# A change to a kernel

A Trainium2 kernel in raw Bass. Each change is traced through the code before it is run; then its result is given, and at the end why.

## The inputs

From the reference program:

~~~python
D_MODEL = 1024
BATCH = 1
SEQ = 512
DEPTH = 1
DEC_BATCH = 8
DEC_SEQ = 8
PAST_LEN = 4096
PAGE_SIZE = 128
RET_HEADS = 4
RET_DK = 128
RET_DV = 128
GLA_HEADS = 4
GLA_DK = 64
GLA_DV = 128
GLA_GATE_RANK = 16
GLA_GATE_NORM = 16.0
CHUNK = 64
ROPE_BASE = 10000.0
N_EXPERTS = 64
TOP_K = 8
N_GROUPS = 8
TOPK_GROUPS = 4
EXPERT_FF = 256
SHARED_FF = 256
ROUTED_SCALE = 2.5
MOE_BLOCK = 128
EPS = 1e-6
RET_QK_W = RET_HEADS * RET_DK
RET_V_W = RET_HEADS * RET_DV
GLA_QK_W = GLA_HEADS * GLA_DK
GLA_V_W = GLA_HEADS * GLA_DV
MIX_W = RET_V_W + GLA_V_W
IN_WIDTHS = (RET_QK_W, RET_QK_W, RET_V_W, RET_V_W,
             GLA_QK_W, GLA_QK_W, GLA_V_W, GLA_V_W, GLA_GATE_RANK)
IN_W = sum(IN_WIDTHS)
IN_SPLITS = tuple(int(s) for s in np.cumsum(IN_WIDTHS)[:-1])
kernel_name = "hybrid_retention_gla_moe_step"
_drawn_inputs = setup_inputs
def setup_inputs(seed: int = 0) -> dict:
    key = jax.random.key(seed)
    ks = jax.random.split(key, 32)
    f32 = jnp.float32
    def nrm(k, shape, scale):
        return jax.random.normal(k, shape, f32) * scale
    L = DEPTH
    D = D_MODEL
    return {
        "x_prompt": nrm(ks[0], (BATCH, SEQ, D), 1.0),
        "x_sample": nrm(ks[1], (DEC_BATCH, DEC_SEQ, D), 1.0),
        "state_ret": nrm(ks[2], (L, DEC_BATCH, RET_HEADS, RET_DK, RET_DV), 0.5),
        "state_gla": nrm(ks[3], (L, DEC_BATCH, GLA_HEADS, GLA_DK, GLA_DV), 1.0),
        "c_prompt": nrm(ks[4], (BATCH, D), 1.0),
        "c_sample": nrm(ks[5], (DEC_BATCH, D), 1.0),
        "w_ada": nrm(ks[6], (L, D, 6 * D), 0.2 * D ** -0.5),
        "b_ada": nrm(ks[7], (L, 6 * D), 0.02),
        "norm_pre_mix": 1.0 + nrm(ks[8], (L, D), 0.05),
        "norm_post_mix": 1.0 + nrm(ks[9], (L, D), 0.05),
        "norm_pre_ffn": 1.0 + nrm(ks[10], (L, D), 0.05),
        "norm_post_ffn": 1.0 + nrm(ks[11], (L, D), 0.05),
        "w_in": nrm(ks[12], (L, D, IN_W), D ** -0.5),
        "gla_gate_up": nrm(ks[13], (L, GLA_GATE_RANK, GLA_QK_W), GLA_GATE_RANK ** -0.5),
        "gla_gate_bias": nrm(ks[14], (L, GLA_QK_W), 0.1),
        "ret_norm_w": 1.0 + nrm(ks[15], (L, RET_HEADS, RET_DV), 0.05),
        "ret_norm_b": nrm(ks[16], (L, RET_HEADS, RET_DV), 0.02),
        "gla_norm_w": 1.0 + nrm(ks[17], (L, GLA_HEADS, GLA_DV), 0.05),
        "w_out": nrm(ks[18], (L, MIX_W, D), MIX_W ** -0.5),
        "w_router": nrm(ks[19], (L, D, N_EXPERTS), D ** -0.5),
        "router_bias": nrm(ks[20], (L, N_EXPERTS), 0.01),
        "w_exp_gate": nrm(ks[21], (L, N_EXPERTS, D, EXPERT_FF), D ** -0.5),
        "w_exp_up": nrm(ks[22], (L, N_EXPERTS, D, EXPERT_FF), D ** -0.5),
        "w_exp_down": nrm(ks[23], (L, N_EXPERTS, EXPERT_FF, D), EXPERT_FF ** -0.5),
        "w_sh_gate": nrm(ks[24], (L, D, SHARED_FF), D ** -0.5),
        "w_sh_up": nrm(ks[25], (L, D, SHARED_FF), D ** -0.5),
        "w_sh_down": nrm(ks[26], (L, SHARED_FF, D), SHARED_FF ** -0.5),
    }
def setup_inputs(seed=0):
    import zlib
    import numpy as np
    out = dict(_drawn_inputs(seed))
    spreads = {}
    factors = {'norm_post_mix': 6.328,
     'norm_pre_ffn': 2.808,
     'norm_post_ffn': 8.0,
     'ret_norm_w': 6.888,
     'ret_norm_b': 8.0,
     'gla_norm_w': 5.802}
    for name, (base, spread) in spreads.items():
        noise = np.random.default_rng([zlib.crc32(name.encode()), seed]).standard_normal(out[name].shape)
        drawn = base * np.exp(spread * noise) if base else spread * noise
        out[name] = jnp.asarray(drawn.astype(out[name].dtype))
    for name, factor in factors.items():
        out[name] = (out[name] * factor).astype(out[name].dtype)
    return out
~~~

## The kernel

This version passes the check below. Parts that the changes do not touch are left out, as marked.

~~~python
import concourse.bass as bass
from concourse import mybir
from concourse.alu_op_type import AluOpType as ALU
from contextlib import ExitStack
import numpy as np
F32 = mybir.dt.float32
F32R = mybir.dt.float32r
I32 = mybir.dt.int32
U32 = mybir.dt.uint32
ACT = mybir.ActivationFunctionType
AX = mybir.AxisListType
P = 128
D = 1024
KT = D // P
SEQ, SB, SS = 512, 8, 8
NS = SB * SS
N = SEQ + NS
PT = SEQ // P
NT = PT + 1
ROWS = [P] * PT + [NS]
H, DK, GK, DV, RANK = 4, 128, 64, 128, 16
HP = H // 2
CH = 64
NCH = SEQ // CH
RET_W, GK_W = H * DK, H * GK
C_RQ, C_RK, C_RV, C_RG = 0, RET_W, 2 * RET_W, 3 * RET_W
C_GQ = 4 * RET_W
C_GK = C_GQ + GK_W
C_GV = C_GK + GK_W
C_GG = C_GV + RET_W
C_GA = C_GG + RET_W
IN_W = C_GA + RANK
C_GO = C_GQ
E, G, TOPK, TOPG, FF = 64, 8, 8, 4, 256
FK = FF // P
EPS = 1e-6
SCALE = 2.5
PAST = 4096
NCOND = 1 + SB
GAMMA = [1.0 - 2.0 ** (-5.0 - h) for h in range(H)]
EMPTY = 8192.0
FAR = 1.0e6
T = 104
MAXC = -(-N // T)
MAX_BLOCKS = E + N * TOPK // T
MIN_BLOCKS = -(-N * TOPK // T)
ECOL = E + 1
U = 4
RING = 2
AHEAD = 4
GATHER_AHEAD = 3
_consts = {}
_width = 0
def _col(name, n):
    global _width
    _consts[name] = (_width, n)
    _width += n
for _n, _w in [("ident", P), ("ones", P), ("before", P), ("maskg", P), ("gmid", P), ("gcum", P), ("gend", P),
               ("gmid_s", NS), ("gcum_s", NS), ("gend_s", NS), ("maskg_s", NS), ("chunk", 2), ("chunk_s", SB),
               ("dret", H * SEQ), ("dret_s", H * NS), ("cos", NT * 64), ("sin", NT * 64), ("kpow", NT * H),
               ("qpow_s", H * NS), ("seq_cols", SB * NS), ("seq_rows", SB), ("selp", P), ("sels", NS),
               ("upto", E), ("count", P), ("tok", NT), ("tok8", NT)]:
    _col(_n, _w)
CONST_W = _width
MOD0 = CONST_W
PROJ0 = MOD0 + 6 * D
WORK0 = PROJ0 + NT * IN_W
HT0 = WORK0 + 10752
ST0 = HT0 + KT * N
ARENA_W = ST0 + 6 * D
RING_AT = [WORK0, ST0]
W_COLS = (2 * KT * FF, FK * D)
def _constants():
    a = np.zeros((P, CONST_W), np.float32)
    def put(name, v):
        v = np.asarray(v, np.float32)
        v = v.reshape(v.shape[0], -1)
        o, n = _consts[name]
        assert v.shape[1] == n, (name, v.shape, n)
        a[:v.shape[0], o:o + n] = v
# ... lines 81 to 84 left out
    def gates(size, chunk, suffix):
        j, t = np.arange(size)[:, None], np.arange(size)[None, :]
        same = j // chunk == t // chunk
        mid = t // chunk * chunk + chunk // 2 - 1
        cum = same & (j <= t)
        put("gcum" + suffix, cum / 16.0)
        put("gmid" + suffix, (cum.astype(float) - (same & (j <= mid))) / 16.0)
        put("gend" + suffix, (same & (j > t)) / 16.0)
        put("maskg" + suffix, cum)
        put("chunk" + suffix, (j // chunk == np.arange(size // chunk)[None, :]) / 16.0)
# ... lines 95 to 104 left out
    pos = np.concatenate([np.arange(SEQ), np.tile(PAST + np.arange(SS), SB), np.zeros(P - NS)]).astype(np.float32)
# ... lines 106 to 120 left out
    put("sels", (np.arange(NCOND)[:, None] == 1 + np.arange(NS)[None, :] // SS))
    put("upto", np.arange(E)[:, None] <= np.arange(E)[None, :])
    put("count", np.broadcast_to(i[None, :], (P, P)))
    tok = np.arange(NT)[None, :] * P + i[:, None]
    put("tok", tok - EMPTY)
    put("tok8", tok * TOPK - 1 - EMPTY)
    return a
def hybrid_step(nc, x_prompt, x_sample, state_ret, state_gla, c_prompt, c_sample, w_ada, b_ada, norm_pre_mix,
                norm_post_mix, norm_pre_ffn, norm_post_ffn, w_in, gla_gate_up, gla_gate_bias, ret_norm_w,
                ret_norm_b, gla_norm_w, w_out, w_router, router_bias, w_exp_gate, w_exp_up, w_exp_down, w_sh_gate,
                w_sh_up, w_sh_down, consts, y_prompt, y_sample, ret_p, gla_p, ret_s, gla_s, mod_rows, h2_rows, expert_rows):
    ctx = ExitStack()
    with ctx:
        def sb(name, shape, dt=F32):
            return ctx.enter_context(nc.sbuf_tensor(name, shape, dt))
        def sem(name):
            return ctx.enter_context(nc.semaphore(name))
        def over_arena(name, at, shape):
            with nc.sbuf_tensor(name + "_from", [P, at], F32), nc.sbuf_tensor(name, shape, F32R) as t:
                return t
        GW = 300
        NG = IN_W // GW
# ... lines 143 to 150 left out
        arena = ctx.enter_context(nc.sbuf_tensor("arena", [P, ARENA_W], F32))
        def region(at, *dims, rows=P, start=0):
            n = int(np.prod(dims))
            v = arena[start:start + rows, at:at + n]
            if len(dims) == 2:
                return v.rearrange("p (a b) -> p a b", a=dims[0])
            if len(dims) == 3:
                return v.rearrange("p (a b c) -> p a b c", a=dims[0], b=dims[1])
            if len(dims) == 4:
                return v.rearrange("p (a b c d) -> p a b c d", a=dims[0], b=dims[1], c=dims[2])
            return v
        def K(name, rows=P):
            o, n = _consts[name]
            return arena[0:rows, o:o + n]
# ... lines 165 to 177 left out
        ss = sb("ss", [P, 4, NT])
        rstd = sb("rstd", [P, 4, NT])
# ... lines 180 to 194 left out
        PR_OFF = [0, 512, 896, 1152]
# ... lines 196 to 216 left out
        shared = region(PROJ0 + 5 * D, NT, D)
        bcg2 = region(PROJ0 + 10 * D, 2, D)
# ... lines 219 to 228 left out
        def small(*dims, rows=P):
            at = small_at[0]
            small_at[0] += int(np.prod(dims))
            assert small_at[0] <= _consts["dret"][0] + H * SEQ
            return region(at, *dims, rows=rows)
# ... lines 234 to 250 left out
        y_rows = region(HT0, 2, D)
        sh_act = region(WORK0 + 6144, NT, FF)
        sh_silu = region(WORK0 + 6144 + NT * FF, 2, FF)
        sh_actT = region(WORK0 + 6144 + (NT + 2) * FF, NT, FK, P)
        info = sb("info", [P, 2, NT * 3])
        slot_info_kept = sb("slot_info_kept", [P, 3 * (MAX_BLOCKS + U)])
        token_idx = sb("token_idx", [P, U], I32)
        row_idx = sb("row_idx", [P, U], I32)
        slot_w = sb("slot_w", [P, U])
        y_buf = [region(WORK0, TOPK, D), region(HT0, TOPK, D)]
        out_buf = region(MOD0, 2, D)
        sq2 = region(MOD0 + 2 * D, D)
        ps = ctx.enter_context(nc.psum_tensor("ps", [P, 8, 512], F32))
        s_const = sem("consts_in")
        s_cond = sem("cond_in")
        s_rows = sem("rows_in")
        s_small = sem("small_in")
# ... lines 268 to 368 left out
        s_sye = sem("shared_ready")
# ... lines 370 to 389 left out
        s_ys = [sem(f"y_rows_out{b}") for b in range(U)]
        s_tick = sem("rows_scattered")
        s_free = sem("y_rows_free")
        s_wt = sem("slot_weight_and_row_ready")
        s_pulse = sem("gpsimd_pulse")
        s_sq = sem("head_squares_ready")
        s_rowtile = sem("row_tile_changed")
        s_hw = sem("head_weights_in")
        s_yb = [sem("y_again0"), sem("y_again1")]
        s_add = sem("combined")
        s_q3 = sem("ffn_square_sum")
        s_r3 = sem("ffn_rstd")
        s_fin = sem("out_ready")
        s_out = sem("outputs_stored")
        GS_BANK, GO_BANK = (5, 0), (7, 1)
        block = ctx.enter_context(nc.Block())
        def tok_rows(a_prompt, a_sample, t):
            return a_prompt[0, t * P:(t + 1) * P, :] if t < PT else a_sample.rearrange("b s d -> (b s) d")
        def last_turn(eng):
            return eng.value_load(tab[0:1, 3, 0:1], min_val=-(-MIN_BLOCKS // U) - 1, max_val=-(-MAX_BLOCKS // U) - 1)
        @block.sync
        def _(sp):
# ... lines 412 to 420 left out
            with sp.Fori(1, 6) as i:
                for b in range(2):
                    sp.wait_ge(s_mod, 2 * i + b - 1)
                    sp.dma_start(w_ada_buf[:, b], ada[:, :, bass.ds((2 * i + b) * 512, 512)]).then_inc(s_wada[b], 16)
            for t in range(2):
                sp.dma_start(x_buf[0:ROWS[t], t % 2], tok_rows(x_prompt, x_sample, t)).then_inc(s_x[t % 2], 16)
            sp.dma_start(gate_up[:, :], gla_gate_up[0]).then_inc(s_small, 16)
            sp.dma_start(gate_bias[:, :], gla_gate_bias[0:1, :].broadcast_to([P, GK_W])).then_inc(s_small, 16)
# ... lines 429 to 434 left out
            for n, at in enumerate((2, 3, 4, 5)):
                sp.dma_start(mod_rows[:, n * D:(n + 1) * D], mod[0:NCOND, at * D:(at + 1) * D]).then_inc(s_mst, 16)
            for t in range(2, NT):
                sp.wait_ge(s_h, t - 1)
                sp.dma_start(x_buf[0:ROWS[t], t % 2], tok_rows(x_prompt, x_sample, t)).then_inc(s_x[t % 2], 16)
            with sp.Fori(1, NG) as g:
                sp.wait_ge(s_wlo, g)
                sp.dma_start(w_in_buf, win[:, :, bass.ds(g * GW, GW)]).then_inc(s_win, 16)
            sp.wait_ge(s_pj, NG * NT)
            sp.dma_start(s0_ret, state_ret[0].rearrange("b h d v -> d b h v")).then_inc(s_st, 16)
# ... lines 445 to 451 left out
            sp.wait_ge(s_rste, 1)
            sp.dma_start(ret_p[0, 0].rearrange("h d v -> d h v"), ret_out).then_inc(s_out, 16)
            sp.wait_ge(s_rkve, 2 * H)
            sp.dma_start(ret_s[0].rearrange("b h d v -> d b h v"), s0_ret).then_inc(s_out, 16)
            sp.wait_ge(s_rso, H)
            sp.wait_ge(s_ro, H)
# ... lines 458 to 460 left out
            for h in range(H):
                sp.dma_start(gla_p[0, 0, h], s_gla[(h % 2) * GK:(h % 2 + 1) * GK, NCH, h // 2, :]).then_inc(s_out, 16)
            sp.wait_ge(s_gkve, 2 * H)
            for h in range(H):
                sp.dma_start(gla_s[0, :, h].rearrange("b d v -> d b v"),
                             s0_gla[(h % 2) * GK:(h % 2 + 1) * GK, :, h // 2, :]).then_inc(s_out, 16)
            sp.wait_ge(s_goe, NT)
            sp.wait_ge(s_out, 16 * (2 + 2 * H))
            sp.dma_start(w_out_buf, w_out[0].rearrange("(k p) n -> p k n", p=P)).then_inc(s_wout, 16)
            sp.dma_start(bc2[:, 0:3].rearrange("p c d -> p (c d)"), mod_rows[0:1, 0:3 * D].broadcast_to([P, 3 * D])).then_inc(s_bc2, 16)
# ... lines 471 to 473 left out
            for t in range(NT):
                if t >= 2:
                    sp.wait_ge(s_x1, t - 1)
                sp.dma_start(x_buf[0:ROWS[t], t % 2], tok_rows(x_prompt, x_sample, t)).then_inc(s_xr[t % 2], 16)
                if t == 2:
                    sp.dma_start(bcg2[:, 0], mod_rows[0:1, 3 * D:4 * D].broadcast_to([P, D])).then_inc(s_bcg, 16)
                    for b in range(SB):
                        sp.dma_start(bcg2[b * SS:(b + 1) * SS, 1],
                                     mod_rows[1 + b:2 + b, 3 * D:4 * D].broadcast_to([SS, D])).then_inc(s_bcg, 16)
            for t in range(NT):
                sp.wait_ge(s_h2, t + 1)
                sp.dma_start(h2_rows[t * P:t * P + ROWS[t], :], h2_buf[0:ROWS[t], t % 2]).then_inc(s_h2d[t % 2], 16)
            def load_block(j, b, wait):
                r = b % RING
                e = sp.value_load(tab[0:1, 2, bass.ds(j, 1)] if not isinstance(j, int) else tab[0:1, 2, j:j + 1],
                                  min_val=0, max_val=E - 1)
                if wait:
                    sp.wait_ge(s_gu, j - RING + 1)
                gate = w_exp_gate[0, bass.ds(e, 1)].rearrange("a (p k) f -> (a p) k f", k=KT)
                up = w_exp_up[0, bass.ds(e, 1)].rearrange("a (p k) f -> (a p) k f", k=KT)
                down = w_exp_down[0, bass.ds(e, 1)].rearrange("a (p k) d -> (a p) k d", k=FK)
                sp.dma_start(w_gu[r][:, 0], gate).then_inc(s_wgu[b], 16)
                sp.dma_start(w_gu[r][:, 1], up).then_inc(s_wgu[b], 16)
                if wait:
                    sp.wait_ge(s_dlo, j - RING + 1)
                sp.dma_start(w_dn[r], down).then_inc(s_wdn[b], 16)
            sp.wait_ge(s_tab, 1)
            sp.wait_ge(s_wo, NT)
            sp.wait_ge(s_h2, NT)
            for j in range(U):
                load_block(j, j, j >= RING)
            last = last_turn(sp)
            with sp.Fori(0, last) as i:
                for b in range(U):
                    load_block(i * U + (U + b), b, True)
            sp.wait_ge(s_y, last * U + U)
            sp.wait_ge(s_tick, 1)
            rows_by_tok = expert_rows.rearrange("(n k) d -> n k d", k=TOPK)
            for t in range(NT):
                if t >= 2:
                    sp.wait_ge(s_add, t - 1)
                sp.dma_start(y_buf[t % 2][0:ROWS[t]], rows_by_tok[t * P:t * P + ROWS[t]]).then_inc(s_yb[t % 2], 16)
                if t >= 1:
                    sp.wait_ge(s_fin, t)
                    sp.dma_start(tok_rows(y_prompt, y_sample, t - 1), out_buf[0:ROWS[t - 1], (t - 1) % 2]).then_inc(s_out, 16)
            sp.wait_ge(s_fin, NT)
            sp.dma_start(tok_rows(y_prompt, y_sample, NT - 1), out_buf[0:ROWS[NT - 1], (NT - 1) % 2]).then_inc(s_out, 16)
            sp.wait_ge(s_out, 16 * (2 + 2 * H + NT))
        @block.gpsimd
        def _(g):
            steps = [0]
            def step(ins):
                steps[0] += 1
                ins.then_inc(s_g, 1)
                g.wait_ge(s_g, steps[0])
            g.sem_inc(s_free, 2)
            step(g.memset(minus_half[:, :], -0.5))
            def inverse_root(out, total, cols, width, ready):
                step(g.tensor_scalar(out, total, 1.0 / width, EPS, ALU.mult, ALU.add))
                g.tensor_tensor(out, out, minus_half[0:out.shape[0], 0:cols], ALU.pow).then_inc(ready, 1)
            for t in range(NT):
                R = ROWS[t]
                g.wait_ge(s_ss, t + 1)
                inverse_root(rstd[0:R, 0, t:t + 1], ss[0:R, 0, t:t + 1], 1, D, s_rs)
            for t in range(NT):
                R = ROWS[t]
                g.wait_ge(s_nv, t + 1)
                inverse_root(head_rs[0:R, t], head_ss[0:R, t], 2 * H, DV, s_nr)
            for t in range(NT):
                R = ROWS[t]
                g.wait_ge(s_q1, t + 1)
                inverse_root(rstd[0:R, 1, t:t + 1], ss[0:R, 1, t:t + 1], 1, D, s_r1)
                g.wait_ge(s_q2, t + 1)
                inverse_root(rstd[0:R, 2, t:t + 1], ss[0:R, 2, t:t + 1], 1, D, s_r2)
            last_gather = g.to_reg(N - 1)
            last_scatter = g.to_reg(N * TOPK - 1)
            def gather(j, b, wait=True):
                g.wait_ge(s_idx, j + 1)
                if wait:
                    g.wait_ge(s_xt, j - 1)
                g.sem_inc(s_pulse, 1)
                g.indirect_dma_start(x_rows[0:T, b % 2], None, h2_rows[:, :],
                                     bass.IndirectOffsetOnAxis(token_idx[0:T, b:b + 1].bitcast(U32), 0),
                                     bounds_check=last_gather, oob_is_err=False).then_inc(s_xg[b % 2], 16)
            def scatter(j, b):
                g.wait_ge(s_ya, j + 2)
                g.wait_ge(s_yv, j + 2)
                g.sem_inc(s_pulse, 1)
                g.indirect_dma_start(expert_rows[:, :], bass.IndirectOffsetOnAxis(row_idx[0:T, b:b + 1].bitcast(U32), 0),
                                     y_rows[0:T, b % 2], None, bounds_check=last_scatter,
                                     oob_is_err=False).then_inc(s_ys[b], 16)
            g.wait_ge(s_sye, NT)
            step(g.memset(x_rows, 0.0))
            g.wait_ge(s_h2, NT)
            g.wait_ge(s_h2d[0], 48)
            g.wait_ge(s_h2d[1], 32)
            g.wait_ge(s_tab, 1)
            for j in range(GATHER_AHEAD):
                gather(j, j, j >= 2)
            def turn(i, is_last):
                for b in range(U):
                    if not is_last or b + GATHER_AHEAD < U:
                        gather(i * U + (b + GATHER_AHEAD), (b + GATHER_AHEAD) % U)
                    scatter(i * U + b, b)
                    g.wait_ge(s_ys[b], 16 * i + 16)
                    g.sem_inc(s_free, 1)
            last = last_turn(g)
            with g.Fori(0, last) as i:
                turn(i, False)
            turn(last, True)
            g.sem_inc(s_tick, 1)
            for t in range(NT):
                R = ROWS[t]
                g.wait_ge(s_q3, t + 1)
                inverse_root(rstd[0:R, 3, t:t + 1], ss[0:R, 3, t:t + 1], 1, D, s_r3)
        @block.scalar
        def _(a):
            steps = [0]
            def step(ins):
                steps[0] += 1
                ins.then_inc(s_a, 1)
                a.wait_ge(s_a, steps[0])
            def high_part(g, b):
                a.wait_ge(s_win, 16 * g + 16)
                if not (isinstance(g, int) and g < 2):
                    a.wait_ge(s_pj, g * NT - NT)
                a.activation(w_hi[b][:, :, :], w_in_buf, ACT.Copy).then_inc(s_whi, 1)
# ... lines 601 to 604 left out
            for n in range(4):
                a.wait_ge(s_bc, n + 1)
                R = P if n < 2 else NS
                a.activation(bc1[0:R, n].rearrange("p (c n) -> p c n", c=2), ps[0:R, 2 * n:2 * n + 2], ACT.Copy).then_inc(s_bc_ev, 1)
            for t in range(NT):
                R = ROWS[t]
                a.wait_ge(s_x[t % 2], 16 * (t // 2 + 1))
                if t:
                    a.wait_ge(s_ss, t)
                a.activation(square_junk[0:R], x_buf[0:R, t % 2], ACT.Square, accum_out=ss[0:R, 0, t:t + 1]).then_inc(s_ss, 1)
                if t == 0:
                    a.wait_ge(s_mst, 64)
# ... lines 617 to 623 left out
            def projected(g):
                for t in range(NT):
                    a.wait_ge(s_pj, g * NT + (t + 1))
                    a.activation(proj[0:ROWS[t], t, bass.ds(g * GW, GW)], ps[0:ROWS[t], t, 0:GW],
                                 ACT.Copy).then_inc(s_pj_ev, 1)
# ... lines 629 to 636 left out
            for t in range(NT):
                R = ROWS[t]
# ... lines 639 to 660 left out
            for t in range(NT):
                R = ROWS[t]
# ... lines 663 to 672 left out
            for t in range(NT):
                R = ROWS[t]
# ... lines 675 to 688 left out
            for t in range(NT):
                R = ROWS[t]
                step(a.activation(proj[0:R, t, C_RG:C_RG + RET_W], proj[0:R, t, C_RG:C_RG + RET_W], ACT.Silu))
                a.activation(proj[0:R, t, C_GG:C_GG + RET_W], proj[0:R, t, C_GG:C_GG + RET_W], ACT.Silu).then_inc(s_ng, 1)
            for t in range(NT):
                R = ROWS[t]
                a.wait_ge(s_nq, t + 1)
                step(a.activation(proj[0:R, t, C_RK:C_RK + RET_W], proj[0:R, t, C_RQ:C_RQ + RET_W], ACT.Square))
                a.activation(proj[0:R, t, C_RV:C_RV + RET_W], proj[0:R, t, C_GO:C_GO + RET_W], ACT.Square).then_inc(s_sq, 1)
            for t in range(NT):
                R = ROWS[t]
# ... lines 700 to 704 left out
            for t in range(NT):
                R = ROWS[t]
                a.wait_ge(s_wo, t + 1)
                a.activation(sq_junk2[0:R].rearrange("p (c n) -> p c n", c=2), ps[0:R, 2 * (t % 2):2 * (t % 2) + 2],
                             ACT.Square, accum_out=ss[0:R, 1, t:t + 1]).then_inc(s_q1, 1)
                a.wait_ge(s_q1, t + 1)
                a.wait_ge(s_x1, t + 1)
                a.activation(sq_junk2[0:R], x1[0:R, t], ACT.Square, accum_out=ss[0:R, 2, t:t + 1]).then_inc(s_q2, 1)
                a.wait_ge(s_q2, t + 1)
                for half in range(2):
# ... lines 715 to 718 left out
            for t in range(NT):
                R = ROWS[t]
                a.wait_ge(s_lg, t + 1)
                a.activation(scores[0:R, t], ps[0:R, 6 + t % 2, 0:E], ACT.Sigmoid).then_inc(s_sig, 1)
            for t in range(NT):
                R = ROWS[t]
# ... lines 725 to 728 left out
            for t in range(NT):
                R = ROWS[t]
# ... lines 731 to 733 left out
            for t in range(NT):
                R = ROWS[t]
                a.wait_ge(s_sy, t + 1)
                a.activation(shared[0:R, t].rearrange("p (c n) -> p c n", c=2), ps[0:R, 4 + 2 * (t % 2):6 + 2 * (t % 2)],
                             ACT.Copy).then_inc(s_sye, 1)
            def silu(j, b):
                a.wait_ge(s_gu, j + 1)
                a.activation(silu_g[0:T, b % 2], ps[0:T, b % 2, 0:FF], ACT.Silu).then_inc(s_si, 1)
            def x_low(j, b):
                a.wait_ge(s_xt, j + 1)
                a.activation(xT[:, b % 2, 0:4, :], ps[:, 4, 0:4 * T].rearrange("p (k r) -> p k r", k=4), ACT.Copy).then_inc(s_xta, 1)
            def down_high(j, b, turns):
                a.wait_ge(s_wdn[b % U], 16 * turns)
                if not (isinstance(j, int) and j < 1):
                    a.wait_ge(s_y, j)
                a.activation(down_hi[:, :, :], w_dn[b % RING], ACT.Copy).then_inc(s_dhi, 1)
            a.wait_ge(s_tab, 1)
            a.wait_ge(s_sye, NT)
            for j in range(2):
                x_low(j, j)
# ... lines 754 to 756 left out
            def turn(i, is_last):
                for b in range(U):
                    if not is_last or b + 1 < U:
                        silu(i * U + (b + 1), b + 1)
                    if not is_last or b + 2 < U:
                        x_low(i * U + (b + 2), b + 2)
                    a.wait_ge(s_y, i * U + (b + 1))
                    a.wait_ge(s_wt, i * (2 * U) + (2 * b + 2))
                    a.wait_ge(s_free, i * U + (b + 1))
                    a.activation(y_rows[0:T, b % 2, 0:512], ps[0:T, 2], ACT.Copy, scale=slot_w[0:T, b:b + 1]).then_inc(s_ya, 1)
                    if not is_last or b + 1 < U:
                        down_high(i * U + (b + 1), b + 1, i + ((b + 1) // U + 1))
            last = last_turn(a)
            with a.Fori(0, last) as i:
                turn(i, False)
            turn(last, True)
            for t in range(NT):
                R = ROWS[t]
                a.wait_ge(s_add, t + 1)
                a.activation(sq2[0:R], y_buf[t % 2][0:R, 0], ACT.Square, accum_out=ss[0:R, 3, t:t + 1]).then_inc(s_q3, 1)
                a.wait_ge(s_q3, t + 1)
        @block.vector
        def _(v):
            steps = [0]
            def step(ins):
                steps[0] += 1
                ins.then_inc(s_v, 1)
                v.wait_ge(s_v, steps[0])
            def mark(ins, s, k):
                ins.then_inc(s, 1)
                v.wait_ge(s, k)
            def hT_low_part(t):
                R = ROWS[t]
                for half in range(2):
                    v.wait_ge(s_hT, 2 * t + half + 1)
                    at = (slice(None), slice(4 * half, 4 * half + 4), slice(t * P, t * P + R))
                    v.tensor_tensor(hT_lo[at], ps[:, (2 * t + half) % 4].rearrange("p (k r) -> p k r", k=4)[:, :, 0:R],
                                    hT_hi[at].bitcast(F32), ALU.subtract).then_inc(s_hTl, 1)
            def low_part(g, b):
                v.wait_ge(s_whi, g + 1)
                v.tensor_tensor(w_lo[b][:, :, :], w_in_buf, w_hi[b][:, :, :].bitcast(F32), ALU.subtract).then_inc(s_wlo, 1)
# ... lines 798 to 802 left out
            with v.Fori(0, 6) as i:
                for b in range(2):
                    v.wait_ge(s_mod, 2 * i + b + 1)
                    v.tensor_tensor(mod[0:NCOND, bass.ds((2 * i + b) * 512, 512)], ps[0:NCOND, b],
                                    ada_bias[:, bass.ds((2 * i + b) * 512, 512)], ALU.add).then_inc(s_mod_ev, 1)
            v.wait_ge(s_mod_ev, 2 + 12)
            for at, n, one in ((1, 0, 1.0), (2, 1, 0.0), (4, 2, 1.0), (5, 3, 0.0)):
# ... lines 810 to 812 left out
            for t in range(NT):
                R = ROWS[t]
                if t == 0:
                    v.wait_ge(s_bc_ev, 4)
                A, S = (0, 1) if t < PT else (2, 3)
# ... lines 818 to 831 left out
            def rotate(t):
                R = ROWS[t]
                qk = proj[0:R, t, 0:2 * RET_W].rearrange("p (h c d) -> p h c d", h=2 * H, c=2)
                lo, hi = qk[:, :, 0], qk[:, :, 1]
                c = K("cos", R)[:, t * 64:(t + 1) * 64].unsqueeze(1).broadcast_to([R, 2 * H, 64])
                s = K("sin", R)[:, t * 64:(t + 1) * 64].unsqueeze(1).broadcast_to([R, 2 * H, 64])
                r4 = [rot[0:R, n].rearrange("p (h d) -> p h d", h=2 * H) for n in range(4)]
                for n, (x, f) in enumerate(((lo, c), (hi, s), (lo, s), (hi, c))):
                    step(v.tensor_tensor(r4[n], x, f, ALU.mult))
                step(v.tensor_tensor(lo, r4[0], r4[1], ALU.subtract))
                mark(v.tensor_tensor(hi, r4[2], r4[3], ALU.add), s_rot, t + 1)
# ... lines 843 to 853 left out
            for t in range(NT):
                R = ROWS[t]
# ... lines 856 to 901 left out
            for t in range(NT):
                R = ROWS[t]
# ... lines 904 to 911 left out
            for t in range(NT):
                R = ROWS[t]
# ... lines 914 to 921 left out
            for t in range(NT):
                R = ROWS[t]
# ... lines 924 to 968 left out
            for t in range(NT):
                R = ROWS[t]
                v.wait_ge(s_sq, t + 1)
                mark(v.tensor_reduce(head_ss[0:R, t], proj[0:R, t, C_RK:C_RK + 2 * RET_W].rearrange("p (h v) -> p h v", h=2 * H), AX.X, ALU.add), s_nv, t + 1)
            for t in range(NT):
                R = ROWS[t]
# ... lines 975 to 992 left out
            for t in range(NT):
                R = ROWS[t]
# ... lines 995 to 1011 left out
            for t in range(NT):
                R = ROWS[t]
# ... lines 1014 to 1036 left out
                step(v.tensor_scalar(inf[:, :, 0], tk, 0.0, K("tok", R)[:, t:t + 1], ALU.mult, ALU.add))
                step(v.tensor_tensor_scan(sel2[0:R], tk, zeros[0:R], 0.0, ALU.add, ALU.add))
                mark(v.tensor_scalar(inf[:, :, 1], sel2[0:R], K("tok8", R)[:, t:t + 1], None, ALU.add), s_tk, t + 1)
# ... lines 1040 to 1062 left out
            mark(v.tensor_scalar(in_reach[:, :], K("count", E), blocks_e[:, 2:3], None, ALU.is_ge), s_rch, 1)
# ... lines 1064 to 1066 left out
            step(v.tensor_tensor(c_row, K("count", 1), ps[0:1, 3, P:2 * P], ALU.subtract))
# ... lines 1068 to 1073 left out
            step(v.tensor_scalar(n_row, K("count", 1), float(U), rowf[:, 3, 0:1], ALU.mult, ALU.is_lt))
# ... lines 1075 to 1077 left out
            def slots(j, b):
                col = v.value_load(tab[0:1, 0, bass.ds(j, 1)] if not isinstance(j, int) else tab[0:1, 0, j:j + 1],
                                   min_val=0, max_val=(MAXC * ECOL - 1) * NT)
                e = v.value_load(tab[0:1, 1, bass.ds(j, 1)] if not isinstance(j, int) else tab[0:1, 1, j:j + 1],
                                 min_val=0, max_val=E * NT * 3)
                v.tensor_copy(info[:, b % 2], info_tab[:, bass.ds(e, NT * 3)]).then_inc(s_oh, 1)
                v.tensor_tensor(onehot[:, b % 2], K("count")[:, 0:T].unsqueeze(1).broadcast_to([P, NT, T]),
                                pos_tab[:, bass.ds(col, NT)].unsqueeze(2).broadcast_to([P, NT, T]),
                                ALU.is_equal).then_inc(s_oh, 1)
            def slot_info(j, b):
                v.wait_ge(s_info, j + 1)
                at = 3 * j if isinstance(j, int) else j * 3
                v.tensor_copy(slot_info_kept[0:T, bass.ds(at, 3)], ps[0:T, 7, 0:3]).then_inc(s_kept, 1)
                v.tensor_scalar(token_idx[0:T, b:b + 1], ps[0:T, 7, 0:1], EMPTY, None, ALU.add).then_inc(s_idx, 1)
            def row_and_weight(j, b):
                v.wait_ge(s_kept, j + 1)
                at = 3 * j if isinstance(j, int) else j * 3
                v.tensor_copy(slot_w[0:T, b:b + 1], slot_info_kept[0:T, bass.ds(at + 2, 1)]).then_inc(s_wt, 1)
                v.tensor_scalar(row_idx[0:T, b:b + 1], slot_info_kept[0:T, bass.ds(at + 1, 1)], EMPTY, None,
                                ALU.add).then_inc(s_wt, 1)
            def act(j, b):
                v.wait_ge(s_si, j + 1)
                v.tensor_tensor(act_rows[0:T, b % 2].rearrange("q (k p) -> q k p", k=FK),
                                silu_g[0:T, b % 2].rearrange("q (p k) -> q k p", k=FK),
                                ps[0:T, b % 2, FF:2 * FF].rearrange("q (p k) -> q k p", k=FK), ALU.mult).then_inc(s_act, 1)
            def act_T(j, b):
                v.wait_ge(s_at, j + 1)
                raw = ps[:, 6, 0:FK * T].rearrange("p (k r) -> p k r", k=FK)
                v.tensor_copy(actT_hi[:, b % 2], raw).then_inc(s_ate, 1)
                v.wait_ge(s_ate, j * 2 + 1)
                v.tensor_tensor(actT_lo[:, b % 2], raw, actT_hi[:, b % 2].bitcast(F32), ALU.subtract).then_inc(s_ate, 1)
            def down_low(j, b):
                v.wait_ge(s_dhi, j + 1)
                v.tensor_tensor(down_lo[:, :, :], w_dn[b % RING], down_hi[:, :, :].bitcast(F32), ALU.subtract).then_inc(s_dlo, 1)
            def x_high(j, b):
                v.wait_ge(s_xt, j + 1)
                v.tensor_copy(xT[:, b % 2, 4:8, :], ps[:, 5, 0:4 * T].rearrange("p (k r) -> p k r", k=4)).then_inc(s_xtv, 1)
            v.wait_ge(s_sye, NT)
            v.wait_ge(s_h2d[0], 48)
            v.wait_ge(s_h2d[1], 32)
# ... lines 1118 to 1126 left out
            def turn(i, is_last):
                for b in range(U):
                    if not is_last or b + 1 < U:
                        act(i * U + (b + 1), b + 1)
                    if not is_last or b + 2 < U:
                        x_high(i * U + (b + 2), b + 2)
                    if not is_last or b + AHEAD < U:
                        slots(i * U + (b + AHEAD), b + AHEAD)
                    v.wait_ge(s_y, i * U + (b + 1))
                    v.wait_ge(s_wt, i * (2 * U) + (2 * b + 2))
                    v.wait_ge(s_free, i * U + (b + 1))
                    v.tensor_scalar(y_rows[0:T, b % 2, 512:1024], ps[0:T, 3], slot_w[0:T, b:b + 1], None, ALU.mult).then_inc(s_yv, 1)
                    if not is_last or b + 1 < U:
                        act_T(i * U + (b + 1), b + 1)
                        row_and_weight(i * U + (b + 1), (b + 1) % U)
                        down_low(i * U + (b + 1), b + 1)
                    if not is_last or b + AHEAD < U:
                        slot_info(i * U + (b + AHEAD), (b + AHEAD) % U)
            last = last_turn(v)
            with v.Fori(0, last) as i:
                turn(i, False)
            turn(last, True)
            v.wait_ge(s_bcg, 16 * (1 + SB))
            for t in range(NT):
                R = ROWS[t]
                o = t // PT
                v.wait_ge(s_yb[t % 2], 16 * (t // 2 + 1))
                y = y_buf[t % 2][0:R]
                step(v.tensor_tensor(y[:, 0:4], y[:, 0:4], y[:, 4:8], ALU.add))
                step(v.tensor_tensor(y[:, 0:2], y[:, 0:2], y[:, 2:4], ALU.add))
                step(v.tensor_tensor(y[:, 0], y[:, 0], y[:, 1], ALU.add))
                mark(v.tensor_tensor(y[:, 0], y[:, 0], shared[0:R, t], ALU.add), s_add, t + 1)
                v.wait_ge(s_r3, t + 1)
                if t >= 2:
                    v.wait_ge(s_out, 16 * (2 + 2 * H + t - 1))
                ob = out_buf[0:R, t % 2]
                step(v.scalar_tensor_tensor(out=ob, in0=y[:, 0], scalar=rstd[0:R, 3, t:t + 1], in1=bcg2[0:R, o],
                                            op0=ALU.mult, op1=ALU.mult))
                mark(v.tensor_tensor(ob, ob, x1[0:R, t], ALU.add), s_fin, t + 1)
        @block.tensor
        def _(pe):
            pe.wait_ge(s_const, 16)
            pe.wait_ge(s_silu, 1)
# ... lines 1170 to 1181 left out
            def broadcast(col, sample, bank):
                sel_rows = K("sels", NCOND) if sample else K("selp", NCOND)
                R = NS if sample else P
                for half in range(2):
                    o = pe.matmul(ps[0:R, bank + half], sel_rows, mod[0:NCOND, col * D + half * 512:col * D + half * 512 + 512],
                                  start=True, stop=True)
                o.then_inc(s_bc, 1)
# ... lines 1189 to 1191 left out
            def transpose_rows(src, t, banks, done, free, ahead, base=0):
                R = ROWS[t]
                for half in range(2):
                    n = 2 * t + half
                    if n >= ahead:
                        pe.wait_ge(free, base + n - ahead + 1)
                    for k in range(4):
                        kk = 4 * half + k
                        o = pe.transpose(ps[:, banks + n % ahead, k * P:k * P + R], src(kk), ident[0:R, 0:R])
                    o.then_inc(done, 1)
# ... lines 1202 to 1223 left out
            for h in range(H):
                for J in range(PT):
# ... lines 1226 to 1228 left out
                    pe.matmul(ps[:, 4 + J % 2, 0:n], qkT[:, H + h, J * P:(J + 1) * P], qkT[:, h, J * P:SEQ],
                              start=True, stop=True).then_inc(s_sc, 1)
                if h:
                    pe.wait_ge(s_rp, h)
                pe.matmul(ps[0:NS, 1, 0:NS], qkT[:, H + h, SEQ:N], qkT[:, h, SEQ:N], start=True, stop=True).then_inc(s_rsc, 1)
                for J in range(PT):
                    o = pe.matmul(ps[:, 0, h * DV:(h + 1) * DV], proj[:, J, C_RK + h * DK:C_RK + (h + 1) * DK],
# ... lines 1236 to 1263 left out
            for n in range(NT + 1):
                if n < NT:
                    if n >= 2:
                        pe.wait_ge(s_gate, n - 1)
                    R = ROWS[n]
# ... lines 1269 to 1277 left out
            for t in range(NT):
                R = ROWS[t]
# ... lines 1280 to 1291 left out
            for t in range(NT):
                R = ROWS[t]
# ... lines 1294 to 1354 left out
            def mixed_transposed(t):
                pe.wait_ge(s_nd, t + 1)
                transpose_rows(lambda k: proj[0:ROWS[t], t, (C_RQ + k * P) if k < 4 else (C_GO + (k - 4) * P):
                                              (C_RQ + k * P + P) if k < 4 else (C_GO + (k - 4) * P + P)],
                               t, 4, s_mt, s_mte, 2)
            def out_mm(t):
                pe.wait_ge(s_mte, 2 * t + 2)
                if t >= 2:
                    pe.wait_ge(s_x1, t - 1)
                for half in range(2):
                    for k in range(KT):
                        o = pe.matmul(ps[0:ROWS[t], 2 * (t % 2) + half], hT[:, k, t * P:t * P + ROWS[t]],
                                      w_out_buf[:, k, half * 512:half * 512 + 512], start=(k == 0), stop=(k == KT - 1))
                o.then_inc(s_wo, 1)
            def h2_transposed(t):
                pe.wait_ge(s_h2, t + 1)
                transpose_rows(lambda k: h2_buf[0:ROWS[t], t % 2, k * P:(k + 1) * P], t, 6, s_h2t, s_h2T, 2)
# ... lines 1372 to 1408 left out
            for t in range(NT):
                R = ROWS[t]
# ... lines 1411 to 1416 left out
            def shared_down(t):
                R = ROWS[t]
                if t >= 2:
                    pe.wait_ge(s_sye, t - 1)
                for half in range(2):
                    for k in range(FK):
                        o = pe.matmul(ps[0:R, 4 + 2 * (t % 2) + half], sh_actT[:, t, k, 0:R],
                                      w_sh_down_buf[:, k, half * 512:half * 512 + 512], start=(k == 0), stop=(k == FK - 1))
                o.then_inc(s_sy, 1)
# ... lines 1426 to 1436 left out
            def slot_info(j, b):
                pe.wait_ge(s_oh, j * 2 + 2)
                if not (isinstance(j, int) and j < 1):
                    pe.wait_ge(s_idx, j)
                    pe.wait_ge(s_kept, j)
                for t in range(NT):
                    o = pe.matmul(ps[0:T, 7, 0:3], onehot[:, b % 2, t], info[:, b % 2, t * 3:(t + 1) * 3],
                                  start=(t == 0), stop=(t == NT - 1))
                o.then_inc(s_info, 1)
            def x_transposed(i, b):
                pe.wait_ge(s_xg[b % 2], 16 * (i * (U // 2) + (b // 2 + 1)))
                for k in range(KT):
                    o = pe.transpose(ps[:, 4 + k // 4, (k % 4) * T:(k % 4 + 1) * T], x_rows[0:T, b % 2, k * P:(k + 1) * P],
                                     ident[0:T, 0:T])
                o.then_inc(s_xt, 1)
            def gate_up_mm(j, b, turns):
                pe.wait_ge(s_wgu[b % U], 32 * turns)
                pe.wait_ge(s_xta, j + 1)
                pe.wait_ge(s_xtv, j + 1)
                for k in range(KT):
                    o = pe.matmul(ps[0:T, b % 2], xT[:, b % 2, k], w_gu[b % RING][:, :, k, :], start=(k == 0), stop=(k == KT - 1))
                o.then_inc(s_gu, 1)
            def act_transposed(j, b):
                pe.wait_ge(s_act, j + 1)
                for k in range(FK):
                    o = pe.transpose(ps[:, 6, k * T:(k + 1) * T], act_rows[0:T, b % 2, k * P:(k + 1) * P], ident[0:T, 0:T])
                o.then_inc(s_at, 1)
            def down_mm(j, b):
                pe.wait_ge(s_dlo, j + 1)
                pe.wait_ge(s_ate, j * 2 + 2)
                pe.wait_ge(s_ya, j + 1)
                pe.wait_ge(s_yv, j + 1)
                for half in range(2):
                    for k in range(FK):
                        for n, (x, w) in enumerate(((actT_hi, down_hi), (actT_hi, down_lo), (actT_lo, down_hi))):
                            o = pe.matmul(ps[0:T, 2 + half], x[:, b % 2, k], w[:, k, half * 512:half * 512 + 512],
                                          start=(k == 0 and n == 0), stop=(k == FK - 1 and n == 2))
                o.then_inc(s_y, 1)
# ... lines 1475 to 1481 left out
            def turn(i, is_last):
                for b in range(U):
                    if not is_last or b + 1 < U:
                        gate_up_mm(i * U + (b + 1), b + 1, i + ((b + 1) // U + 1))
                    if not is_last or b + 2 < U:
                        x_transposed(i, b + 2)
                    down_mm(i * U + b, b)
                    if not is_last or b + 1 < U:
                        act_transposed(i * U + (b + 1), b + 1)
                    if not is_last or b + AHEAD < U:
                        slot_info(i * U + (b + AHEAD), b + AHEAD)
# ... lines 1493 to 1496 left out
def kernel(**inputs):
# ... lines 1498 to 1508 left out
    for name in names + ["consts"]:
        a = arrays["in_" + name]
        args.append(nc.dram_tensor("in_" + name, a.shape, mybir.dt.from_np(a.dtype), kind="ExternalInput").ap())
    outs = [("y_prompt", (1, SEQ, D)), ("y_sample", (SB, SS, D)), ("ret_prompt", (1, 1, H, DK, DV)),
            ("gla_prompt", (1, 1, H, GK, DV)), ("ret_sample", (1, SB, H, DK, DV)), ("gla_sample", (1, SB, H, GK, DV))]
    for name, shape in outs:
        args.append(nc.dram_tensor("out_" + name, shape, F32, kind="ExternalOutput").ap())
    args.append(nc.dram_tensor("mod_rows", (NCOND, 4 * D), F32, kind="Internal").ap())
    args.append(nc.dram_tensor("h2_rows", (N, D), F32, kind="Internal").ap())
    args.append(nc.dram_tensor("expert_rows", (N * TOPK, D), F32, kind="Internal").ap())
# ... lines 1519 to 1522 left out
~~~

## The check

Each version is built for the chip and then run in the instruction-level simulator with its race detector on. The run must end, and the outputs must be finite and agree with the reference within bounds. A version can fail by a data race, a semaphore race, a deadlock, NaN or inf, wrong values, a read of memory that it has not written, or a refusal by the build. The simulator fills memory that was never written with NaN and refuses most reads of bytes that still belong to an earlier tile. The race detector takes semaphore waits and drains, with what follows from them, as order. Queue order serves between TensorE's matmuls and transposes, except in the row-tile case below; on another engine it does not order a compute instruction's write after an earlier compute instruction's read, whatever the distance. It also counts as data races, when nothing orders them, two engines on one PSUM bank and 32-partition quadrant, reads included; two matmuls from different row tiles of one tiling mode into one bank and quadrant; and two Pool instructions in which different Q7 cores both read or both write the same 16 partitions, the cores being counted from each operand's start partition. A wait on an engine's compute instruction covers its earlier compute instructions. Most reads of SBUF or PSUM bytes last written under another tensor's name are refused, padding included.

## Change 1, to the kernel above

~~~diff
--- before.py
+++ after.py
@@ -59,7 +59,7 @@
                ("gmid_s", NS), ("gcum_s", NS), ("gend_s", NS), ("maskg_s", NS), ("chunk", 2), ("chunk_s", SB),
                ("dret", H * SEQ), ("dret_s", H * NS), ("cos", NT * 64), ("sin", NT * 64), ("kpow", NT * H),
                ("qpow_s", H * NS), ("seq_cols", SB * NS), ("seq_rows", SB), ("selp", P), ("sels", NS),
-               ("upto", E), ("count", P), ("tok", NT), ("tok8", NT)]:
+               ("upto", E), ("count", P), ("tok", NT), ("tok8", NT), ("pad_row", 1)]:
     _col(_n, _w)
 CONST_W = _width
 MOD0 = CONST_W
@@ -124,6 +124,7 @@
     tok = np.arange(NT)[None, :] * P + i[:, None]
     put("tok", tok - EMPTY)
     put("tok8", tok * TOPK - 1 - EMPTY)
+    put("pad_row", N + i[:, None])
     return a
 def hybrid_step(nc, x_prompt, x_sample, state_ret, state_gla, c_prompt, c_sample, w_ada, b_ada, norm_pre_mix,
                 norm_post_mix, norm_pre_ffn, norm_post_ffn, w_in, gla_gate_up, gla_gate_bias, ret_norm_w,
@@ -257,7 +258,7 @@
         token_idx = sb("token_idx", [P, U], I32)
         row_idx = sb("row_idx", [P, U], I32)
         slot_w = sb("slot_w", [P, U])
-        y_buf = [region(WORK0, TOPK, D), region(HT0, TOPK, D)]
+        ffn_rows = region(WORK0, NT, D)
         out_buf = region(MOD0, 2, D)
         sq2 = region(MOD0 + 2 * D, D)
         ps = ctx.enter_context(nc.psum_tensor("ps", [P, 8, 512], F32))
@@ -395,8 +396,8 @@
         s_sq = sem("head_squares_ready")
         s_rowtile = sem("row_tile_changed")
         s_hw = sem("head_weights_in")
-        s_yb = [sem("y_again0"), sem("y_again1")]
-        s_add = sem("combined")
+        s_init = sem("shared_rows_stored")
+        s_yb = [sem("ffn_rows_low_in"), sem("ffn_rows_high_in")]
         s_q3 = sem("ffn_square_sum")
         s_r3 = sem("ffn_rstd")
         s_fin = sem("out_ready")
@@ -500,22 +501,24 @@
             sp.wait_ge(s_tab, 1)
             sp.wait_ge(s_wo, NT)
             sp.wait_ge(s_h2, NT)
-            for j in range(U):
-                load_block(j, j, j >= RING)
+            for j in range(RING):
+                load_block(j, j, False)
+            for t in range(NT):
+                sp.wait_ge(s_sye, t + 1)
+                sp.dma_start(expert_rows[t * P:t * P + ROWS[t], :], shared[0:ROWS[t], t]).then_inc(s_init, 16)
+            for j in range(RING, U):
+                load_block(j, j, True)
             last = last_turn(sp)
             with sp.Fori(0, last) as i:
                 for b in range(U):
                     load_block(i * U + (U + b), b, True)
             sp.wait_ge(s_y, last * U + U)
             sp.wait_ge(s_tick, 1)
-            rows_by_tok = expert_rows.rearrange("(n k) d -> n k d", k=TOPK)
-            for t in range(NT):
-                if t >= 2:
-                    sp.wait_ge(s_add, t - 1)
-                sp.dma_start(y_buf[t % 2][0:ROWS[t]], rows_by_tok[t * P:t * P + ROWS[t]]).then_inc(s_yb[t % 2], 16)
-                if t >= 1:
-                    sp.wait_ge(s_fin, t)
-                    sp.dma_start(tok_rows(y_prompt, y_sample, t - 1), out_buf[0:ROWS[t - 1], (t - 1) % 2]).then_inc(s_out, 16)
+            for t in range(NT):
+                sp.dma_start(ffn_rows[0:ROWS[t], t], expert_rows[t * P:t * P + ROWS[t], :]).then_inc(s_yb[t // 3], 16)
+            for t in range(NT - 1):
+                sp.wait_ge(s_fin, t + 1)
+                sp.dma_start(tok_rows(y_prompt, y_sample, t), out_buf[0:ROWS[t], t % 2]).then_inc(s_out, 16)
             sp.wait_ge(s_fin, NT)
             sp.dma_start(tok_rows(y_prompt, y_sample, NT - 1), out_buf[0:ROWS[NT - 1], (NT - 1) % 2]).then_inc(s_out, 16)
             sp.wait_ge(s_out, 16 * (2 + 2 * H + NT))
@@ -546,7 +549,6 @@
                 g.wait_ge(s_q2, t + 1)
                 inverse_root(rstd[0:R, 2, t:t + 1], ss[0:R, 2, t:t + 1], 1, D, s_r2)
             last_gather = g.to_reg(N - 1)
-            last_scatter = g.to_reg(N * TOPK - 1)
             def gather(j, b, wait=True):
                 g.wait_ge(s_idx, j + 1)
                 if wait:
@@ -560,8 +562,7 @@
                 g.wait_ge(s_yv, j + 2)
                 g.sem_inc(s_pulse, 1)
                 g.indirect_dma_start(expert_rows[:, :], bass.IndirectOffsetOnAxis(row_idx[0:T, b:b + 1].bitcast(U32), 0),
-                                     y_rows[0:T, b % 2], None, bounds_check=last_scatter,
-                                     oob_is_err=False).then_inc(s_ys[b], 16)
+                                     y_rows[0:T, b % 2], None, compute_op=ALU.add).then_inc(s_ys[b], 16)
             g.wait_ge(s_sye, NT)
             step(g.memset(x_rows, 0.0))
             g.wait_ge(s_h2, NT)
@@ -577,6 +578,7 @@
                     scatter(i * U + b, b)
                     g.wait_ge(s_ys[b], 16 * i + 16)
                     g.sem_inc(s_free, 1)
+            g.wait_ge(s_init, 16 * NT)
             last = last_turn(g)
             with g.Fori(0, last) as i:
                 turn(i, False)
@@ -772,8 +774,8 @@
             turn(last, True)
             for t in range(NT):
                 R = ROWS[t]
-                a.wait_ge(s_add, t + 1)
-                a.activation(sq2[0:R], y_buf[t % 2][0:R, 0], ACT.Square, accum_out=ss[0:R, 3, t:t + 1]).then_inc(s_q3, 1)
+                a.wait_ge(s_yb[t // 3], 48 if t < 3 else 32)
+                a.activation(sq2[0:R], ffn_rows[0:R, t], ACT.Square, accum_out=ss[0:R, 3, t:t + 1]).then_inc(s_q3, 1)
                 a.wait_ge(s_q3, t + 1)
         @block.vector
         def _(v):
@@ -1093,8 +1095,8 @@
                 v.wait_ge(s_kept, j + 1)
                 at = 3 * j if isinstance(j, int) else j * 3
                 v.tensor_copy(slot_w[0:T, b:b + 1], slot_info_kept[0:T, bass.ds(at + 2, 1)]).then_inc(s_wt, 1)
-                v.tensor_scalar(row_idx[0:T, b:b + 1], slot_info_kept[0:T, bass.ds(at + 1, 1)], EMPTY, None,
-                                ALU.add).then_inc(s_wt, 1)
+                v.tensor_scalar(row_idx[0:T, b:b + 1], slot_info_kept[0:T, bass.ds(at, 1)], EMPTY, K("pad_row", T),
+                                ALU.add, ALU.min).then_inc(s_wt, 1)
             def act(j, b):
                 v.wait_ge(s_si, j + 1)
                 v.tensor_tensor(act_rows[0:T, b % 2].rearrange("q (k p) -> q k p", k=FK),
@@ -1150,17 +1152,11 @@
             for t in range(NT):
                 R = ROWS[t]
                 o = t // PT
-                v.wait_ge(s_yb[t % 2], 16 * (t // 2 + 1))
-                y = y_buf[t % 2][0:R]
-                step(v.tensor_tensor(y[:, 0:4], y[:, 0:4], y[:, 4:8], ALU.add))
-                step(v.tensor_tensor(y[:, 0:2], y[:, 0:2], y[:, 2:4], ALU.add))
-                step(v.tensor_tensor(y[:, 0], y[:, 0], y[:, 1], ALU.add))
-                mark(v.tensor_tensor(y[:, 0], y[:, 0], shared[0:R, t], ALU.add), s_add, t + 1)
                 v.wait_ge(s_r3, t + 1)
                 if t >= 2:
                     v.wait_ge(s_out, 16 * (2 + 2 * H + t - 1))
                 ob = out_buf[0:R, t % 2]
-                step(v.scalar_tensor_tensor(out=ob, in0=y[:, 0], scalar=rstd[0:R, 3, t:t + 1], in1=bcg2[0:R, o],
+                step(v.scalar_tensor_tensor(out=ob, in0=ffn_rows[0:R, t], scalar=rstd[0:R, 3, t:t + 1], in1=bcg2[0:R, o],
                                             op0=ALU.mult, op1=ALU.mult))
                 mark(v.tensor_tensor(ob, ob, x1[0:R, t], ALU.add), s_fin, t + 1)
         @block.tensor
~~~

### Trace

1. Hunks in order.
 - `_consts` gains `("pad_row", 1)`, so `CONST_W` and every later arena offset move by one fp32 word. `_constants` fills the column with N + i.
 - `y_buf` (2 × 8 × D words) becomes `ffn_rows = region(WORK0, NT, D)`.
 - `s_add` goes, `s_init` appears, and `s_yb` is reused with new counts.
 - SP loads two blocks, stores `shared` into `expert_rows` rows 0..575, then loads two more blocks. Its tail loads five row tiles and then stores outputs.
 - Pool's scatter gains `compute_op=ALU.add` and loses its bounds check. A wait on `s_init` precedes the turns.
 - ACT's tail reads `ffn_rows`.
 - `row_idx` now comes from slot column 0 and is clamped by `pad_row`.
 - The vector tail loses four adds and the `s_yb` wait.

2. Size of the arena. The constants come to 896+256+10+2048+256+640+20+256+512+8+128+64+64+128+10 = 5296 words, now 5297. The rest is 6144+18000+10752+4608+6144, so the arena goes from 50944 to 50945 words, or 203780 bytes. Growth is 4 bytes, perhaps more with padding. The full total needs left-out tensors.
 `over_arena` places F32R tensors after a filler of `at` words. 5296 words is a multiple of 32 bytes and 5297 is not. If the allocator rounds each tensor up, those overlays would sit a few words past their regions. The offsets passed and the allocator's rounding are not printed, so this stays open and carries only a little weight.

3. Is `pad_row` overwritten before its use? It is the last constant column, below `MOD0`. `small` is asserted to end no later than the end of `dret`. The constants DMA lands before `s_const`, and the neighbouring `count` is still read in the turns. The bytes are written under `arena` and read under `arena`. Sound.

4. Value of `row_idx`. `inf[:, :, 0]` is token − 8192. A real slot for token 300 gives −7892 + 8192 = 300, and min(300, 576+q) = 300. A pad slot matches no onehot, so column 0 is 0, which gives 8192 and min(8192, 576+q) = 576+q. The highest pad row is 576+103 = 679, and `expert_rows` has 4608 rows, so dropping the bound causes no out-of-range index. The operand is `[T, 1]` fp32 with all partitions from 0. Legal for VectorE.

5. Are indices unique in one scatter? The Trainium skill's DMA page says that a repeated destination row in an accumulate-add keeps only one addend. One block serves one expert, whose tokens are distinct, and pad slots get 576+q for distinct q. The rows are unique.

6. Accumulates across blocks. Trip i=0, b=0: `scatter(0,0)`, then `g.wait_ge(s_ys[0], 16)`. Then b=1 scatters and waits on `s_ys[1]` for 16. At i=1 the target is 32. Only one scatter is in flight, and each waits for its full count before the next. The read-modify-write hazard between accumulates closes on that wait. Accumulate on the Pool queue is the permitted form.

7. Init against scatter. SP stores five tiles with `then_inc(s_init, 16)`, total 80, and Pool waits `16 * NT` = 80 before the first `turn`. Only the full sum is tested, so partial counts cannot meet it. Rows 0..575 are therefore initialised. What holds rows 576..679 before the first accumulate?

8. `expert_rows` is `kind="Internal"`. The only plain store into it is `expert_rows[t * P:t * P + ROWS[t], :]`: t=0 covers 0..127, t=3 covers 384..511, t=4 covers 512..575. Nothing printed touches 576 upward except the accumulating scatter. In the old version those scatter indices were 8192 and were skipped by `bounds_check=last_scatter`; now they land in range and, with `compute_op=ALU.add`, the DMA reads the destination before writing it.
 Are there pad slots? 4608 picks in blocks of 104 make 44.3, so even perfect packing leaves some, and the division by expert leaves many more. Turns of U=4 also run spare blocks. The first scatter containing a pad slot reads bytes that were never written. Their fill is NaN, and NaN + 0 writes NaN back.

9. Does that NaN reach an output? The final load reads only `expert_rows[t * P:t * P + ROWS[t], :]`, up to row 575. The outputs stay finite, so only the read itself offends: a DMA reads unwritten DRAM. A check on outputs alone would miss it.

10. Could the new SP order deadlock? SP issues blocks 0 and 1, then waits `s_sye` 1..5, produced by ACT from `shared_down` on PE. ACT already waits `a.wait_ge(s_sye, NT)` before `x_low`, so block 2's `s_gu` 1 comes after `s_sye` anyway. Blocks 2 and 3 then wait on `s_gu` 1 and 2, as before. Ring 0 ends at WORK0+6144, where `sh_act` begins, so early weights do not touch shared buffers. No cycle appears.

11. `ffn_rows` spans WORK0..WORK0+5120, inside ring 0. Its loads follow `s_y` = last·U+U and `s_tick`. The last `down_mm` waited on `s_dlo`, which follows `s_dhi`, so weight readers are done. `s_tick` follows the last `s_ys` wait, so the scatter data has landed.

12. Tail counts. Tiles 0..2 give `s_yb[0]` 48 and tiles 3, 4 give `s_yb[1]` 32; ACT waits on exactly those sums. The vector's removed `s_yb` wait is covered by `s_r3` ← `s_q3` ← `s_yb`. SP's removed `s_add` wait guarded buffer reuse, which no longer happens. `sq2` is ACT's alone, with `s_q3` waited each trip.

13. `out_buf` reuse. At t=2 the vector waits `s_out` 16·11 after the 10 earlier stores, and SP may by then have issued output 1 on the same semaphore. Mixed partial counts are possible by the skill's account of DMA increments. The earlier code had the same two stores in flight: `s_fin` 2 was set before the vector's t=2 wait there too, so the change does not open this window. It is a possible fault at most, not one certain on every schedule.

14. Weighing. Routing, ordering and sums hold: shared plus eight weighted rows per token. The certain event is the accumulate into rows 576..679, which nothing has written; it comes at the first block with padding, before the tail. The overlay shift rests on unseen code. Whether the simulator objects to a DMA accumulate's implicit destination read is the main doubt, since the poisoned rows never come back. The forecast is a read of never-written DRAM, with a clean pass as the close alternative.

Verdict before the run: it reads memory that it has not written, or goes out of bounds (chance of passing: 42 in 100).

### Result

The version failed with a semaphore race.

~~~text
SemaphoreRace: DVE (I-3138) waits for semaphore $254 outputs_stored >= 176, which can be met by SP (I-401) (incremented it to 176) and also by SP (I-403) (incremented it to 192): on hardware the wait may pass after either.
~~~

## Trying a fix

Step 13 saw this window but cleared it wrongly. DVE I-3138 is the vector's wait at t=2, 16 * (10 + 1) = 176, meant for output store 0 (SP I-401). Store 1 (SP I-403, to 192) needs only `s_fin` 2, marked before that wait, so its increments are ordered neither after the wait nor after store 0's. Before the change, the vector first waited on `s_yb[0]` for tile 2's load, queued behind store 0; that likely supplied the order. Moving all loads ahead of the stores removed it. Turns t=3 and t=4 repeat the slip. A repair must order each store after the earlier stores' increments. A wait on `s_out` in SP's loop mends all three turns without another semaphore.

~~~diff
--- before.py
+++ after.py
@@ -519,4 +519,5 @@
             for t in range(NT - 1):
                 sp.wait_ge(s_fin, t + 1)
+                sp.wait_ge(s_out, 16 * (2 + 2 * H + t))
                 sp.dma_start(tok_rows(y_prompt, y_sample, t), out_buf[0:ROWS[t], t % 2]).then_inc(s_out, 16)
             sp.wait_ge(s_fin, NT)
~~~

Store t now starts only after stores 0..t-1 have fully counted, so 176, 192 and 208 each have one meaning. Store 4 needs no such wait: `s_fin` 5 follows the vector's last `s_out` wait, and SP's closing wait counts every store. For t=0 the count 160 is already met, and no cycle arises. The accumulate into the never-written rows 576..679 comes before this wait, so this message did not hide a refusal of it; those rows do not reach an output. Chance of passing: 77 in 100.

The patched version passed the check.

The pass confirms that ordering the output stores removes the semaphore race, and that the accumulate into rows 576 to 679 is not refused by this check; the patched version was not run on a chip. The patch is a cure: at each reuse, the vector's count can be met only by the earlier stores. It gives up the overlap of neighbouring output stores, but for the last two. The try's "A repair must order each store after the earlier stores' increments" is too strict. With one semaphore per slot of `out_buf`, the next store on that semaphore would be ordered after the vector's wait by `s_fin`, which serves as well.

## Why change 1 failed

A count of DMA increments by itself protects a reused buffer only if every increment it does not count is ordered after the wait or after the increments it does count. Before the change, tile 2's load, which the vector awaited, stood behind store 0. By the Trainium skill's DMA page, a semaphore write lands after earlier writes of its engine, and both transfers spray over 16, so the load's full count came after every increment of store 0. Within one ring a later packet's write also comes after an earlier packet's read, so store 0 had read its slot by then. That this order kept the check quiet before the change is inferred. On a chip the change could let tile 2 overwrite slot 0 while store 0 still reads it (not run).

The trace in hindsight. Step 13 had the right wait and the right two stores, then closed on "The earlier code had the same two stores in flight". That assumed the old code left the wait equally open, without asking what else the vector had waited for before it came to `s_out`.

Step 12 said the removed `s_yb` wait "is covered by `s_r3`". That holds for the loaded data only. The loads had moved ahead of the stores, so the same chain no longer covers a store. The move alone took that order away; the dropped wait did not, since the vector still waits for the loads through `s_r3`. Step 13's "not one certain on every schedule" also misjudged the check, which reports a wait that two unordered increments can meet.

Step 14, resting on step 8, forecast a refused read of rows 576 to 679. The patched version leaves that accumulate as it was and passes, so the check does not refuse it. Step 9's observation that the final loads stop at row 575 stands, but its "only the read itself offends" does not hold under this check. Step 14's "Routing, ordering and sums hold" was wrong about the ordering of the output stores.

To carry over. When loads that were interleaved with stores on one DMA queue are moved ahead of them, check each wait on the stores' shared semaphore for the order that the wait on a later load used to give. A count that the next store can help fill before the earlier store has counted in full does not by itself protect a reused buffer.
